# A change to a kernel

A Trainium2 kernel in Tile. Each change is traced through the code before it is run; then its result is given, and at the end why.

## The inputs

From the reference program:

~~~python
D_MODEL = 2048
BATCH = 1
SEQ = 256
DEPTH = 1
CHUNK = 64
N_MIXERS = 4
CONV_KERNEL = 31
LN_EPS = 1e-5
RWKV_HEAD_DIM = 64
RWKV_HEADS = D_MODEL // RWKV_HEAD_DIM
DECAY_LORA = 96
AAA_LORA = 96
GATE_LORA = 256
GN_EPS = 64e-5
SHORT_KERNEL = 3
FOX_HEAD_DIM = 128
FOX_HEADS = D_MODEL // FOX_HEAD_DIM
Q_BLOCK = 128
D_FF = 4 * D_MODEL
RMS_EPS = 1e-6
D_MIX = D_MODEL
D_POOL = D_MIX // 2
POOL_WINDOWS = (2, 4, 8, 16)
N_POOL_GROUPS = len(POOL_WINDOWS)
POOL_GROUP = D_POOL // N_POOL_GROUPS
D_ATTN = D_MIX - D_POOL
N_HEADS = 8
HEAD_DIM = D_ATTN // N_HEADS
IDX_HEADS = 16
IDX_DIM = 64
INDEXER_SCALE = (IDX_HEADS * IDX_DIM) ** -0.5
MAX_TOPK = 256
N_BUCKETS = 32
MAX_DISTANCE = 128
PEER_HEADS = 8
PEER_KEYS = 128
N_EXPERTS = PEER_KEYS * PEER_KEYS
PEER_QDIM = 256
PEER_HALF = PEER_QDIM // 2
PEER_TOPK = 16
PEER_CHUNK = 128
ALPHA = (2 * DEPTH) ** 0.25
BETA = (8 * DEPTH) ** -0.25
NEG_INF = -1e30
D_IN = sum(SPLIT_SIZES)
_drawn_inputs = setup_inputs
def setup_inputs(seed=0):
    out = dict(first_inputs(seed))
    for name, value in second_inputs(seed + 1).items():
        if name != "x":
            out[name + "_2"] = value
    return out
def setup_inputs(seed=0):
    import zlib
    import numpy as np
    out = dict(_drawn_inputs(seed))
    spreads = {}
    factors = {'norm1_g': 3.041,
     'cc_b_in': 3.117,
     'cc_ln_g': 2.944,
     'cc_ln_b': 3.298,
     'ln2_b_2': 2.79,
     'norm2_g': 3.358,
     'cc_dw_b': 3.354,
     'cc_b_out': 3.996}
    for name, (base, spread) in spreads.items():
        noise = np.random.default_rng([zlib.crc32(name.encode()), seed]).standard_normal(out[name].shape)
        drawn = base * np.exp(spread * noise) if base else spread * noise
        out[name] = __import__('jax').numpy.asarray(drawn.astype(out[name].dtype))
    for name, factor in factors.items():
        out[name] = (out[name] * factor).astype(out[name].dtype)
    return out
~~~

## The kernel

This version passes the check below. Parts that the changes do not touch are left out, as marked.

~~~python
import math
from contextlib import ExitStack, contextmanager
from functools import partial
import numpy as np
import concourse.bass as bass
import concourse.tile as tile
from concourse import mybir
from concourse._compat import with_exitstack
F32 = mybir.dt.float32
F32R = mybir.dt.float32r
BF16 = mybir.dt.bfloat16
U32 = mybir.dt.uint32
AF = mybir.ActivationFunctionType
OP = mybir.AluOpType
AX = mybir.AxisListType
T = 256
D = 2048
KT = 16
NEG = -1e30
GONE = -3e38
ALPHA = 2.0 ** 0.25
CAND = [(a, 16 // (a + 1)) for a in range(16)]
STARTS = [sum(n for _, n in CAND[:a]) for a in range(16)]
NCAND = sum(n for _, n in CAND)
NM = 4
NPOOL = {'X': 9, 'Y': 7, 0: 7, 1: 7, 15: 5}
NPE = {15: 12}
DIAG_AT = 13
EARLY = 1
NGX = 2
FINAL_POOL = 10
FINAL_ORDER = (0, 2, 10, 4, 6, 12, 8, 14)
FINAL_DVE = (8, 9)
APOOL = 2
WHOLE = (0, 1, 3, 5, 7, 9, 11, 13, 15)
PACE = (0, 0, 2, 6, 7, 7, 7, 7, 7, 7, 7, 7)
LO_GATE = (0, 1)
LO_FROM = 7
NORM_AT = (0.5, 1)
NDEF = 3
RANK_AT = ((3, 1), (3, 3), (4, 1), (4, 3), (5, 2), (6, 1), (7, 1))
LO_Q = (1, 0)
W_AT = ((2, 4, 6, 7), (1, 3, 5, 7))
SECOND_AT = (2, 2)
END_AT = (6, 1)
V_G1, V_G2, V_BIN, V_DWB, V_LNG, V_LNB, V_BOUT, V_FG, V_PS, V_L1G, V_L1B, V_L2G, V_L2B = \
    0, 16, 32, 64, 80, 96, 112, 128, 144, 152, 168, 184, 200
NV = 216
@with_exitstack
def tile_body(ctx: ExitStack, tc: tile.TileContext, xT, vec, dw, w_ccin, w_ccout, w_m1, w_m2,
              w_p, w_ki, pool_w, rel_bias, bucket, w_o, w_q, subk, w_u, w_v, out):
    nc = tc.nc
    PE, ACT, DVE, POOL = nc.tensor, nc.scalar, nc.vector, nc.gpsimd
    const = ctx.enter_context(tc.tile_pool(name="const", bufs=1))
    slots = ctx.enter_context(tc.tile_pool(name="slots", bufs=1))
    wpool = ctx.enter_context(tc.tile_pool(name="wpool", bufs=3))
    work = ctx.enter_context(tc.tile_pool(name="work", bufs=2))
    psum = ctx.enter_context(tc.tile_pool(name="psum", bufs=4, space=bass.MemoryType.PSUM))
    dram = ctx.enter_context(tc.tile_pool(name="dram", bufs=1, space=bass.MemoryType.DRAM))
    cur = [work]
    diag = {}
    @contextmanager
    def phase(name):
        with tc.tile_pool(name=name, bufs=2) as p:
            cur.append(p)
            yield p
            cur.pop()
    def slot(i, shape, dtype=F32, name="s"):
        return slots.tile(shape, dtype, name=f"{name}{i}", tag=f"S{i}", bufs=1)
    def pair(i, j):
        return [slot(i, [128, 8, 2, T], F32R, "A"), slot(j, [128, 8, 2, T], F32R, "A")]
    def aux(shape=None, name="aux"):
        return psum.tile(shape or [128, 512], F32, name=name, tag="aux", bufs=4)
    def bank():
        return psum.tile([128, 512], F32, name="mm", tag="mm", bufs=4)
    def wk(name, shape=None, dtype=F32, bufs=2, tag=None):
        return work.tile(shape or [128, T], dtype, name=name, tag=tag or name, bufs=bufs)
    def pk(name, shape=None, dtype=F32, bufs=2, tag=None):
        return cur[-1].tile(shape or [128, T], dtype, name=name, tag=tag or name, bufs=bufs)
    x = slot(0, [128, KT, T], name="x")
    raw0 = []
    for i in range(4):
        nc.sync.dma_start(x[:, 4 * i:4 * i + 4], xT[:, 4 * i:4 * i + 4])
        raw0.append(wpool.tile([128, 4, 256], F32, name="wraw", tag="wraw", bufs=5))
        nc.sync.dma_start(raw0[i], w_ccin[0, i])
    vc = const.tile([128, NV], F32, name="vc")
    nc.gpsimd.dma_start(vc, vec)
    dwt = const.tile([128, KT, 31], F32, name="dwt")
    nc.gpsimd.dma_start(dwt, dw)
    ones = const.tile([128, 128], F32, name="ones")
    POOL.memset(ones, 1.0)
    jp = const.tile([128, T], F32, name="jp")
    POOL.iota(jp, pattern=[[1, T]], base=0, channel_multiplier=-1, allow_small_or_imprecise_dtypes=True)
    ident = const.tile([128, 128], F32, name="ident")
    DVE.tensor_scalar(ident, jp[:, :128], 0.0, None, op0=OP.is_equal)
    iota = const.tile([128, 128], F32, name="iota")
    POOL.iota(iota, pattern=[[1, 128]], base=0, channel_multiplier=0, allow_small_or_imprecise_dtypes=True)
    def col(v, i):
        return vc[:, v + i:v + i + 1]
    def blk(b):
        return slice(128 * b, 128 * b + 128)
    def sub(eng, out_, a, b):
        return eng.tensor_tensor(out_, a, b, OP.subtract)
    lo_eng = [[DVE]]
    nchunk = [0]
    def split_w(src, n=256):
        raw = wpool.tile([128, 4, 256], F32, name="wraw", tag="wraw", bufs=5)
        nc.sync.dma_start(raw[:, :, :n] if n < 256 else raw, src)
        hi = wpool.tile([128, 4, 256], F32R, name="whi", tag="whi", bufs=4)
        lo = wpool.tile([128, 4, 256], F32R, name="wlo", tag="wlo", bufs=4)
        m = 128 if n < 256 else 256
        ACT.activation(hi[:, :, :m], raw[:, :, :m], AF.Copy)
        engs = lo_eng[0]
        sub(engs[nchunk[0] % len(engs)], lo[:, :, :m], raw[:, :, :m], hi[:, :, :m])
        nchunk[0] += 1
        return hi, lo, raw
    def mm3(ps, hi, lo, k, o, A, kt, fine=False):
        cs = blk(o)
        a = A[kt // 8][:, kt % 8]
        if fine:
            PE.matmul(ps[:, :T], hi[:, k, cs], a[:, 0], start=kt == 0, stop=False)
            PE.matmul(ps[:, :T], hi[:, k, cs], a[:, 1], start=False, stop=False)
        else:
            PE.matmul(ps, hi[:, k, cs], a, start=kt == 0, stop=False)
        PE.matmul(ps[:, :T], lo[:, k, cs], a[:, 0], start=False, stop=kt == KT - 1)
    def groups(srcs, A, evac, gis, fine=False, after=(), mid=None, mm=mm3):
        ps = [[bank(), bank()] for _ in gis]
        n = 0
        for c in range(4):
            w = []
            for s in srcs:
                with ExitStack() as behind:
                    if n > 2:
                        for i in after:
                            behind.enter_context(tc.issue_after(i.ins))
                    w.append(split_w(s[c]))
                n += 1
            if mid:
                mid(c)
            if c < 3:
                todo = [(i, o, k) for k in range(4) for i in range(len(gis)) for o in range(2)]
            else:
                todo = [(i, o, k) for i in range(len(gis)) for o in range(2) for k in range(4)]
            for j, (i, o, k) in enumerate(todo):
                if mid and 2 * j == len(todo):
                    mid(c + 0.5)
                mm(ps[i][o], w[i][0], w[i][1], k, o, A, 4 * c + k, fine)
        for i, g in enumerate(gis):
            for o in range(2):
                evac(2 * g + o, ps[i][o])
    def group(src, A, evac, gi, fine=False, mid=None):
        groups([src], A, evac, [gi], fine, mid=mid)
    def cross(ps, bias=None):
        c = wk("cross", bufs=3)
        if bias is None:
            ACT.activation(c, ps[:, T:], AF.Copy)
        else:
            ACT.activation(c, ps[:, T:], AF.Identity, bias=bias)
        return c
    def gathered(ps, dst, bias=None):
        c = cross(ps, bias)
        return DVE.tensor_tensor(dst, ps[:, :T], c, OP.add)
    def put_split(A, kt, src, eng=None):
        hi = A[kt // 8][:, kt % 8, 0]
        a = ACT.activation(hi, src, AF.Copy)
        return a, sub(eng or DVE, A[kt // 8][:, kt % 8, 1], src, hi)
    class Stat:
        def __init__(self, plain, n, two=False, late=2):
            self.two = two
            self.nlate = late
            self.kinds = (["s"] if plain else []) + ["q"]
            self.n = n
            self.acc = {}
            self.cnt = {k: 0 for k in self.kinds}
            self.late = {}
            self.ps = None
        def _add(self, k, ap):
            i = self.cnt[k]
            self.cnt[k] += 1
            if self.two:
                if i < 2:
                    self.acc[i] = ap
                else:
                    d = wk("acc" + "sq"[i % 2], bufs=1) if i < 4 else self.acc[i % 2]
                    if i % 2:
                        POOL.tensor_tensor(d, ap, self.acc[1], OP.add)
                    else:
                        DVE.tensor_tensor(d, ap, self.acc[0], OP.add)
                    self.acc[i % 2] = d
                if i == self.n - 1:
                    self.acc[k], self.late[k] = self.acc[0], [self.acc[1]]
            elif i >= self.n - self.nlate and i > 0:
                self.late.setdefault(k, []).append(ap)
            elif i == 0:
                self.acc[k] = ap
            else:
                d = wk("acc" + k, bufs=1) if i == 1 else self.acc[k]
                POOL.tensor_tensor(d, ap, self.acc[k], OP.add)
                self.acc[k] = d
        def add(self, ap, plain=True):
            if "s" in self.kinds and plain:
                self._add("s", ap)
            sq = wk("sq", bufs=4)
            ACT.activation(sq, ap, AF.Square)
            self._add("q", sq)
        def _sum(self, aps, last):
            seq = [(i * 2 + b, ap[k], b) for ap in aps for i, k in enumerate(self.kinds) for b in range(2)]
            for j, (c, ap, b) in enumerate(seq):
                PE.matmul(self.ps[:, c:c + 1], ap[:, blk(b)], ones[:, :1], start=self.ps_new,
                          stop=last and j == len(seq) - 1)
                self.ps_new = False
        def early(self, c=2):
            if c != 2:
                return
            self.ps = aux()
            self.ps_new = True
            self._sum([self.acc], False)
        def finish(self):
            late = [{k: v[j] for k, v in self.late.items()} for j in range(len(self.late.get("q", ())))]
            if self.ps is None:
                self.ps = aux()
                self.ps_new = True
                late.insert(0, self.acc)
            self._sum(late, True)
            return self.ps
    def small(name):
        return wk("t_" + name, [128, 2], bufs=2)
    def rsqrt2(v):
        s = small("sq")
        ACT.activation(s, v, AF.Sqrt)
        y = small("y")
        DVE.reciprocal(y, s)
        t = small("n")
        DVE.tensor_tensor(t, y, y, OP.mult)
        DVE.scalar_tensor_tensor(t, t, -0.5, v, op0=OP.mult, op1=OP.mult)
        r = small("r")
        DVE.scalar_tensor_tensor(r, t, 1.5, y, op0=OP.add, op1=OP.mult)
        return r
    def spread(ps, i, v):
        dg = wk("sq", [128, 2, 128], bufs=4)
        DVE.tensor_tensor(dg, ident[:, None, :].to_broadcast([128, 2, 128]),
                          v[:, :, None].to_broadcast([128, 2, 128]), OP.mult)
        PE.matmul(ps[:, 256 * i:256 * i + 256], ones, dg.rearrange("p b t -> p (b t)"), start=True, stop=True)
    def rms_scale(stat):
        ps = stat.finish()
        v = small("v")
        DVE.tensor_scalar(v, ps[:, :2], 1.0 / D, 1e-6, op0=OP.mult, op1=OP.add)
        return rsqrt2(v)
    class Layer:
        def __init__(self):
            self.st = Stat(True, KT)
            self.st.cnt["s"] = 0
            self.ps = None
            self.tiles = []
            self.nm = None
        def first(self, o, ap):
            self.tiles.append(ap)
            if o == NM - 1:
                self.ps = aux()
                for i, t in enumerate(self.tiles):
                    PE.matmul(self.ps[:, :T], ones, t, start=i == 0, stop=i == NM - 1)
                self.nm = wk("nm", bufs=1)
                ACT.activation(self.nm, self.ps[:, :T], AF.Copy, scale=-1.0 / (128 * NM))
                for t in self.tiles:
                    DVE.tensor_tensor(t, t, self.nm, OP.add)
                    self.st.add(t)
        def rest(self, ap, shifted=True):
            if not shifted:
                DVE.tensor_tensor(ap, ap, self.nm, OP.add)
            self.st.add(ap)
        def scales(self):
            ps = self.st.finish()
            m2 = small("m2")
            DVE.tensor_scalar(m2, ps[:, :2], 1.0 / D, None, op0=OP.mult)
            DVE.tensor_tensor(m2, m2, m2, OP.mult)
            v = small("v")
            DVE.tensor_scalar(v, ps[:, 2:4], 1.0 / D, 1e-5, op0=OP.mult, op1=OP.add)
            DVE.tensor_tensor(v, v, m2, OP.subtract)
            self.r = rsqrt2(v)
            self.sum = ps
        def spread(self):
            self.po = [aux(), aux()]
            spread(self.po[0], 0, self.r)
            dr = small("dr")
            DVE.scalar_tensor_tensor(dr, self.sum[:, :2], 1.0 / D, self.r, op0=OP.mult, op1=OP.mult)
            spread(self.po[1], 0, dr)
        def finish(self):
            self.scales()
            self.spread()
        def apply(self, ap, dst):
            DVE.tensor_tensor(dst, ap, self.po[0][:, :T], OP.mult)
            return DVE.tensor_tensor(dst, dst, self.po[1][:, :T], OP.subtract)
    gx = slot(7, [128, KT, T], name="gx")
    A = pair(1, 2)
    h = slot(6, [128, KT, T], name="h")
    conv = slot(3, [128, KT, T], name="conv")
    ln = Layer()
    lo_eng[0] = [POOL]
    def load_w(src):
        raw = wpool.tile([128, 4, 256], F32, name="wraw", tag="wraw", bufs=5)
        nc.sync.dma_start(raw, src)
        return raw
    def whole(raws, src, hold):
        for c in range(4):
            for k in range(4):
                kt = 4 * c + k
                for j in range(2):
                    PE.matmul(hold[j][:, :T], raws[c][:, k, blk(j)], src[:, kt], start=kt == 0, stop=kt == KT - 1)
    def halves(ws, hold):
        for c in range(4):
            hi, lo, _ = ws[c]
            for k in range(4):
                kt = 4 * c + k
                a = A[kt // 8][:, kt % 8]
                for j in range(2):
                    d = hold[j][:, :T]
                    PE.matmul(d, hi[:, k, blk(j)], a[:, 0], start=kt == 0, stop=False)
                    PE.matmul(d, hi[:, k, blk(j)], a[:, 1], start=False, stop=False)
                    PE.matmul(d, lo[:, k, blk(j)], a[:, 0], start=False, stop=kt == KT - 1)
    def ev_conv(o, ps, scale=None):
        sg = ring("sg", sgs)
        u = us[o % 3]
        val, gate = ps[0][:, :T], ps[1][:, :T]
        if scale is not None:
            DVE.tensor_tensor(sg, gate, scale, OP.mult)
            gate = sg
            v = ring("sg", sgs)
            DVE.tensor_tensor(v, val, scale, OP.mult)
            val = v
        ACT.activation(sg, gate, AF.Sigmoid, bias=col(V_BIN, 16 + o))
        DVE.scalar_tensor_tensor(u[:, 30:], val, col(V_BIN, o), sg, op0=OP.add, op1=OP.mult)
    def do_conv(o):
# ... lines 333 to 338 left out
        def w(k):
            return u[:, k:k + T], dwt[:, o, k:k + 1]
        p = None
        for k in range(npool):
# ... lines 343 to 347 left out
            else:
                ACT.activation(t, a, AF.Copy, scale=b)
                POOL.tensor_tensor(t, t, p, OP.add)
                p = t
        pe = None
# ... lines 353 to 382 left out
        if o >= NM:
            ln.rest(y, shifted=True)
    nr = slot(4, [128, KT, T], name="nr")
    nr = [nr[:, i] for i in range(KT)]
# ... lines 387 to 390 left out
    def ring(name, of):
        turn[name] += 1
        return of[turn[name] % len(of)]
    for u in us:
        POOL.memset(u[:, :30], 0.0)
    st = Stat(False, KT, two=True)
    for kt in range(KT):
        DVE.tensor_scalar(gx[:, kt], x[:, kt], col(V_G1, kt), None, op0=OP.mult)
# ... lines 399 to 412 left out
    for kt in range(KT):
        put_split(A, kt, h[:, kt], POOL if kt % 4 < APOOL else DVE)
    pre = raw7 = None
    for o in range(NGX, KT):
# ... lines 417 to 445 left out
    do_conv(KT - 1)
    lo_eng[0] = [POOL, DVE]
    ln.finish()
    A = pair(4, 5)
    behind = []
    for kt in range(KT):
# ... lines 452 to 461 left out
        fn(out=s)
        a, p = put_split(A, kt, s, POOL)
        if kt == 1:
            behind = [d, a, p]
    st = Stat(False, KT, late=0)
    A2 = pair(1, 2)
    def scaled_split(A, kt, src, g, eng=None):
        hi = A[kt // 8][:, kt % 8, 0]
        ACT.activation(hi, src, AF.Copy, scale=g)
        (eng or DVE).scalar_tensor_tensor(A[kt // 8][:, kt % 8, 1], src, g, hi, op0=OP.mult, op1=OP.subtract)
    def ev_ccout(o, ps):
        c = cross(ps, col(V_BOUT, o))
        DVE.tensor_tensor(x[:, o], ps[:, :T], x[:, o], OP.add)
        DVE.tensor_tensor(x[:, o], x[:, o], c, OP.add)
        scaled_split(A2, o, x[:, o], col(V_G2, o))
        st.add(x[:, o])
    groups([w_ccout[0], w_ccout[1]], A, ev_ccout, [0, 1], after=behind)
    lo_eng[0] = [DVE]
    for g in range(2, 8):
        group(w_ccout[g], A, ev_ccout, g)
    W = 384
    rb = slot(3, [128, 3, W], name="rb")
    nc.gpsimd.dma_start(rb[:32, 0, :8], rel_bias)
    nc.gpsimd.dma_start(rb[:32, 1], bucket)
    row8 = dram.tile([8, W], F32, name="row8")
    rows = dram.tile([128, 8 * W], F32, name="rows")
    ps = aux()
    PE.matmul(ps[:8, :W], rb[:32, 0, :8], rb[:32, 1], start=True, stop=True)
    ACT.activation(rb[:8, 2], ps[:8, :W], AF.Copy)
    nc.gpsimd.dma_start(row8[:, :], rb[:8, 2])
# ... lines 492 to 494 left out
    rB = wk("rB", bufs=1)
    def w1_pass(qt, mid=None):
        acts[qt] = pair(6, 7) if qt % 2 == 0 else pair(4, 5)
        def ev(o, ps):
            v = wk("nrm", bufs=3)
            gathered(ps, v)
            s = wk("sq", bufs=4)
            DVE.scalar_tensor_tensor(s, v, 0.0, v, op0=OP.max, op1=OP.mult)
            put_split(acts[qt], o, s)
        for g in range(8):
            group(w_m1[8 * qt + g], A2, ev, g, mid=mid if g == 0 else None)
    def w2_pass(qt, fin=None):
        def ev(o, ps):
            c = cross(ps)
            y = macc[:, o]
            if qt == 0:
                DVE.tensor_tensor(y, ps[:, :T], c, OP.add)
            else:
                DVE.tensor_tensor(y, ps[:, :T], y, OP.add)
                DVE.tensor_tensor(y, y, c, OP.add)
            if fin:
                fin(o, y)
        for g in range(8):
            group(w_m2[qt, g], acts[qt], ev, g)
    w1_pass(0)
    def scale2_mid(c):
        if c == 1:
            r = rms_scale(st)
            r2 = small("r2")
            DVE.tensor_tensor(r2, r, r, OP.mult)
            rps = aux()
            spread(rps, 0, r2)
            ACT.activation(rB, rps[:, :T], AF.Copy)
# ... lines 528 to 533 left out
    A = pair(1, 2)
    hf = slot(6, [128, KT, T], name="hf")
    st = Stat(False, KT, late=0)
    def fin(o, y):
        DVE.tensor_tensor(y, y, rB, OP.mult)
        DVE.tensor_tensor(x[:, o], x[:, o], y, OP.add)
        ACT.activation(hf[:, o], x[:, o], AF.Copy, scale=col(V_FG, o))
        put_split(A, o, hf[:, o])
        st.add(x[:, o])
# ... lines 543 to 546 left out
    rB = wk("rB", bufs=1)
    def to(dst):
        def ev(o, ps):
            d = dst[:, o]
            gathered(ps, d)
            DVE.tensor_tensor(d, d, rB, OP.mult)
        return ev
    rT = small("rT")
    def scale_mid(c):
        if c == 2:
            r = rms_scale(st)
            DVE.tensor_copy(rT, r)
            rps = aux()
            spread(rps, 0, r)
            ACT.activation(rB, rps[:, :T], AF.Copy)
    for g in range(4):
        group(w_p[16 + g], A, to(pl), g, mid=None if g else scale_mid)
    qiv = slot(7, [128, KT, T], name="qiv")
    qi, vt = qiv[:, :8], qiv[:, 8:].rearrange("p (b c) t -> p b (c t)", b=2)
    M0 = slot(4, [128, 8, 2, T], F32R, "M")
    def mixer(g):
        win = 2 << g
        rc = pk("rc", bufs=1)
        POOL.memset(rc, 1.0 / win)
        for t in range(win - 1):
            POOL.memset(rc[:, t:t + 1], 1.0 / (t + 1))
        pd = []
        for i in range(2):
            src = pl[:, 2 * g + i]
            a = pk("pa", [128, 16 + T], bufs=1)
            c = pk("pb", [128, 16 + T], bufs=1)
            POOL.memset(a[:, :16], 0.0)
            POOL.memset(c[:, :16], 0.0)
            ACT.activation(a[:, 16:], src, AF.Copy)
            now, nxt = a, c
# ... lines 582 to 597 left out
    with phase("pool"):
        for g in range(4):
            group(w_p[g], A, to(qi), g)
            mixer(g)
    bl = slot(0, [128, 2, 8, T], name="bl")
# ... lines 603 to 609 left out
    def y_split(o):
        if o % 7 == 0:
            n = min(7, KT - o)
            t = slot((3, 7, 0)[o // 7], [128, n, 516], F32R, "ys")
            for i, v in enumerate((V_L1G, V_L1B)):
# ... lines 615 to 622 left out
    def ev_o(o, ps):
# ... lines 624 to 639 left out
        if o == NM - 1:
            for kt in range(NM):
                y_split(kt)
            for kt in range(NM, KT):
                DVE.scalar_tensor_tensor(hf[:, kt], hf[:, kt], ALPHA, ln.nm, op0=OP.mult, op1=OP.add)
    def mix_first(mid):
        groups([w_o[0], w_o[1]], M, ev_o, [0, 1], mid=mid)
    with phase("attn"):
        ki = lg[:, 4]
# ... lines 649 to 661 left out
        for kt in range(KT):
            POOL.tensor_tensor(hf[:, kt], hf[:, kt], rB, OP.mult)
        scs = [index[:, 0], index[:, 1]]
        addm = [pk("am") for _ in range(2)]
        def index_heads(b, hp):
# ... lines 667 to 669 left out
            for s in range(2):
                pr = slice(64 * s, 64 * s + 64)
                PE.matmul(ps[s][:, :nk], qi[pr, hp, blk(b)], ki[pr, :nk], start=True, stop=True)
            for s in range(2):
                rl = pk("rl", tag="x2", bufs=2)
# ... lines 675 to 680 left out
        def select(b):
            nk = 128 * (b + 1)
            sc, am = scs[b], addm[b]
            cm = index[:, 2]
            DVE.tensor_scalar(cm[:, :nk], jp[:, :nk], 128.0 * b, NEG, op0=OP.is_gt, op1=OP.mult)
            DVE.tensor_tensor(sc[:, :nk], sc[:, :nk], cm[:, :nk], OP.add)
            for rnd in range(8):
                m8 = pk("m8", [128, 8])
                DVE.max(m8, sc[:, :nk])
                DVE.match_replace(sc[:, :nk], m8, sc[:, :nk], GONE)
            DVE.tensor_scalar(am[:, :nk], sc[:, :nk], -2e38, NEG, op0=OP.is_gt, op1=OP.mult)
            DVE.tensor_tensor(am[:, :nk], am[:, :nk], cm[:, :nk], OP.add)
        for g in range(4):
            group(w_p[4 + g], A, to(qT), g)
            index_heads(0, 2 * g)
            index_heads(0, 2 * g + 1)
        select(0)
        for g in range(4):
            group(w_p[8 + g], A, to(kT), g)
            index_heads(1, 2 * g)
            index_heads(1, 2 * g + 1)
        select(1)
        M1 = slot(5, [128, 8, 2, T], F32R, "M")
        M = [M0, M1]
        def group_tok(src, gi, mid):
            ps = [bank(), bank()]
            for c in range(4):
                hi, lo, _ = split_w(src[c])
                mid(c)
                for k in range(4):
                    kt = 4 * c + k
                    for b in range(2):
                        a = A[kt // 8][:, kt % 8]
                        PE.matmul(ps[b][:, :T], a[:, 0, blk(b)], hi[:, k], start=kt == 0, stop=False)
                        PE.matmul(ps[b][:, :T], a[:, 0, blk(b)], lo[:, k], start=False, stop=False)
                        PE.matmul(ps[b][:, :T], a[:, 1, blk(b)], hi[:, k], start=False, stop=kt == KT - 1)
            for b in range(2):
                ACT.activation(vt[:, b, 256 * gi:256 * gi + 256], ps[b][:, :T], AF.Copy, scale=rT[:, b:b + 1])
        def logits(b, hd):
            nk = 128 * (b + 1)
            ps = aux()
            PE.matmul(ps[:, :nk], qT[:, hd, blk(b)], kT[:, hd, :nk], start=True, stop=True)
            bm = pk("bm", tag="x1")
            POOL.tensor_tensor(bm[:, :nk], bias[:, hd, T - nk:], addm[b][:, :nk], OP.add)
            DVE.scalar_tensor_tensor(lg[:, hd, :nk], ps[:, :nk], 128.0 ** -0.5, bm[:, :nk], op0=OP.mult, op1=OP.add)
        def softmax(b, h0, h1):
# ... lines 727 to 738 left out
        def turn_p(b, hd):
            pt = aux([128, 2, 128])
            for j in range(b + 1):
                PE.transpose(pt[:, j], lg[:, hd, blk(j)], ident)
            pTs[b, hd] = pT = qi[:, 2 * (hd % 4) + b].rearrange("p (j t) -> p j t", j=2)
            ACT.activation(pT[:, :b + 1], pt[:, :b + 1], AF.Copy)
        def pv(b, hd):
            pT = pTs.pop((b, hd))
            po = aux()
            for j in range(b + 1):
                PE.matmul(po[:, :128], vt[:, j, blk(hd)], pT[:, j], start=j == 0, stop=j == b)
            hi = M1[:, hd, 0, blk(b)]
            o32 = wk("nrm", bufs=3)[:, :128]
            ACT.activation(o32, po[:, :128], AF.Copy)
            ACT.activation(hi, o32, AF.Copy)
            DVE.tensor_tensor(M1[:, hd, 1, blk(b)], o32, hi, OP.subtract)
# ... lines 755 to 763 left out
                    turn_p(1, hd)
                elif step == 4:
                    pv(1, hd)
            if step == 2:
                softmax(1, 2 * g, 2 * g + 2)
        def mid_tok(g):
            def mid(c):
                if g == 0:
                    logits(0, 2 * c)
                    logits(0, 2 * c + 1)
                else:
                    if c < 3:
                        heads(g - 1, c)
                    if c < 2 and g > 1:
                        heads(g - 2, 3 + c)
            return mid
        for g in range(4):
            group_tok(w_p[12 + g], g, mid_tok(g))
            if g == 0:
                softmax(0, 0, 8)
        def mid_o(c):
            if c == 0:
                heads(2, 3)
                heads(3, 0)
                heads(3, 1)
                heads(3, 2)
                heads(2, 4)
            if c == 1:
                heads(3, 3)
                heads(3, 4)
        mix_first(mid_o)
    route_pool = phase("route")
    route_pool.__enter__()
    skt = pk("skt", [128, 2, 128], bufs=1)
    nc.gpsimd.dma_start(skt, subk)
    for g in range(2, 8):
        if g == 7:
            lo_eng[0] = [DVE]
        group(w_o[g], M, ev_o, g, g == 7, ln.st.early if g == 7 else None)
    pq = slot(4, [128, KT, T], name="pq")
    def hck(ap):
        return ap.rearrange("p (h c k) -> p h c k", c=2, k=16)
    def hk(ap):
        return ap.rearrange("p (h k) -> p h k", k=16)
    def rank_head(hd):
        for b in range(2):
            ps = aux([128, 2, 128])
            for c in range(2):
                PE.matmul(ps[:, c], pq[:, 2 * hd + c, blk(b)], skt[:, c], start=True, stop=True)
            s = pk("s", [128, 2, 128], bufs=2)
            ACT.activation(s, ps, AF.Copy)
            v, ix = hck(zt(b, "v")), hck(zt(b, "ix").bitcast(U32))
            for c in range(2):
                v0, v1 = v[:, hd, c, :8], v[:, hd, c, 8:]
                DVE.max(v0, s[:, c])
                DVE.max_index(ix[:, hd, c, :8], v0, s[:, c])
                t = pk("tmr", [128, 128])
                DVE.match_replace(t, v0, s[:, c], GONE)
                DVE.max(v1, t)
                DVE.max_index(ix[:, hd, c, 8:], v1, t)
    def ev_q(o, ps):
        gathered(ps, pq[:, o])
    def mm_y(ps, hi, lo, k, o, A, kt, fine):
        t = ys[kt // 7][:, kt % 7]
        PE.matmul(ps[:, :260], hi[:, k, blk(o)], t[:, :260], start=kt == 0, stop=False)
        PE.matmul(ps[:, :T], hi[:, k, blk(o)], t[:, 260:], start=False, stop=False)
        PE.matmul(ps[:, :258], lo[:, k, blk(o)], t[:, :258], start=False, stop=kt == KT - 1)
    def ev_qy(o, ps):
        e = wk("t_e", [128, 4], bufs=4)
        ACT.activation(e, ps[:, T:260], AF.Copy)
        DVE.tensor_tensor(e[:, :2], e[:, :2], e[:, 2:], OP.add)
        DVE.tensor_scalar(e[:, :1], e[:, :1], -1.0, None, op0=OP.mult)
        v = wk("nrm", bufs=3)
        DVE.tensor_tensor(v, ps[:, :T], wide[0], OP.mult)
        DVE.scalar_tensor_tensor(v, wide[1], e[:, :1], v, op0=OP.mult, op1=OP.add)
        ACT.activation(pq[:, o], v, AF.Identity, bias=e[:, 1:2])
    def norm_mid(c):
        if c == NORM_AT[0]:
            ln.scales()
        if c == NORM_AT[1]:
            ln.spread()
            for i in range(2):
                w = wk(("nm", "accs")[i], bufs=1)
                ACT.activation(w, ln.po[i][:, :T], AF.Copy)
                wide.append(w)
    wide = []
    lo_eng[0] = [DVE, POOL]
    groups([w_q[0], w_q[1]], None, ev_qy, [0, 1], mid=norm_mid, mm=mm_y)
    for g in range(2, NDEF):
        groups([w_q[g]], None, ev_qy, [g], mm=mm_y)
    z1 = slot(3, [128, 2, 2048], name="z1")
    z2 = slot(7, [128, 2, 128, 16], name="z2")
    big = z2[:, 0]
    z2f = z2[:, 1].rearrange("p a b -> p (a b)")
    R = z2f[:, :768].rearrange("p (c t) -> p c t", c=3)
    lay = {}
    at = 0
    for n, w in (("v", 256), ("ixf", 256), ("best", 128), ("tr", 384), ("pf", 128), ("pa", 128), ("pb", 128),
                 ("ix", 256), ("pos", 128)):
        lay[n] = (at, w)
        at += w
    def zt(b, n):
        o, w = lay[n]
        return z1[:, b, o:o + w]
    st16 = z2f[:, 1424:1439]
    ln16 = z2f[:, 1440:1455]
    for j in range(1, 16):
        POOL.memset(st16[:, j - 1:j], float(STARTS[j]))
        POOL.memset(ln16[:, j - 1:j], float(CAND[j - 1][1]))
    H = pair(1, 2)
    for kt in range(KT):
        s = hf[:, kt]
        ln.apply(s, s)
        ACT.activation(s, s, AF.Identity, bias=col(V_L1B, kt), scale=col(V_L1G, kt))
        put_split(H, kt, s, DVE if kt % 3 == 0 else POOL)
    lo_eng[0] = [(POOL, DVE)[j] for j in LO_Q]
    for g in range(NDEF, 8):
        def mid(c):
            if (g, c) in RANK_AT:
                rank_head(RANK_AT.index((g, c)))
        group(w_q[g], H, ev_q, g, mid=mid)
    rank_head(7)
    route_pool.__exit__(None, None, None)
    def route(b):
        v, ixf = hck(zt(b, "v")), hck(zt(b, "ixf"))
        POOL.tensor_copy(zt(b, "ixf"), zt(b, "ix").bitcast(U32))
        cd = z2f[:, 1024:1024 + 8 * NCAND].rearrange("p (h c) -> p h c", h=8)
        for a in range(8):
            n = CAND[a][1]
            DVE.tensor_tensor(cd[:, :, STARTS[a]:STARTS[a] + n], v[:, :, 1, :n],
                              v[:, :, 0, a:a + 1].to_broadcast([128, 8, n]), OP.add)
        DVE.tensor_tensor(cd[:, :, STARTS[8]:], v[:, :, 0, 8:], v[:, :, 1, 0:1].to_broadcast([128, 8, 8]), OP.add)
        best = hk(zt(b, "best"))
        pos = hk(zt(b, "pos").bitcast(U32))
        for hd in range(8):
            t = pk("tmr2", [128, NCAND])
            DVE.max(best[:, hd, :8], cd[:, hd])
            DVE.max_index(pos[:, hd, :8], best[:, hd, :8], cd[:, hd])
            DVE.match_replace(t, best[:, hd, :8], cd[:, hd], GONE)
            DVE.max(best[:, hd, 8:], t)
            DVE.max_index(pos[:, hd, 8:], best[:, hd, 8:], t)
        pf, pa, pb = zt(b, "pf"), zt(b, "pa"), zt(b, "pb")
        tr = zt(b, "tr").rearrange("p (c r) -> p c r", c=3)
        DVE.tensor_copy(pf, zt(b, "pos").bitcast(U32))
        DVE.tensor_tensor(big[:, :, :15], pf[:, :, None].to_broadcast([128, 128, 15]),
                          st16[:, None, :].to_broadcast([128, 128, 15]), OP.is_ge)
        DVE.tensor_reduce(pa, big[:, :, :15], axis=AX.X, op=OP.add)
        DVE.tensor_tensor(big[:, :, :15], big[:, :, :15], ln16[:, None, :].to_broadcast([128, 128, 15]), OP.mult)
        DVE.tensor_reduce(pb, big[:, :, :15], axis=AX.X, op=OP.add)
        DVE.tensor_tensor(pb, pf, pb, OP.subtract)
        for c, p in ((0, pa), (1, pb)):
            DVE.tensor_tensor(big, p[:, :, None].to_broadcast([128, 128, 16]),
                              iota[:, None, :16].to_broadcast([128, 128, 16]), OP.is_equal)
            b4 = big.rearrange("p (h k) j -> p h k j", h=8)
            DVE.tensor_tensor(b4, b4, ixf[:, :, c, None, :].to_broadcast([128, 8, 16, 16]), OP.mult)
            DVE.tensor_reduce(tr[:, c], big, axis=AX.X, op=OP.add)
        g3 = hk(tr[:, 2])
        DVE.tensor_tensor(g3, best, best[:, :, 0:1].to_broadcast([128, 8, 16]), OP.subtract)
        ACT.activation(tr[:, 2], tr[:, 2], AF.Exp)
        sm = pk("sm", [128, 8])
        DVE.tensor_reduce(sm, g3, axis=AX.X, op=OP.add)
        DVE.reciprocal(sm, sm)
        DVE.tensor_tensor(g3, g3, sm[:, :, None].to_broadcast([128, 8, 16]), OP.mult)
    def route_end(b):
        tr = zt(b, "tr").rearrange("p (c r) -> p c r", c=3)
        ps = aux([128, 3, 128])
        for i in range(3):
            tc.keep_in_program_order(PE.transpose(ps[:, i], tr[:, i], ident))
        ACT.activation(R[:, :, blk(b)], ps, AF.Copy)
    Gd = dram.tile([8, 128, 128, 32], F32, name="Gd")
    wide4 = [128, 4, 128]
    spare = []
    gates = {}
    gs = []
    def gate_prep(n):
        if not spare:
            more = slot(3, [128, 8, 4, 128], name="hot")
            flat = big.rearrange("p a b -> p (a b)").rearrange("p (n a b) -> p n a b", n=4, a=4)
            spare.extend(flat[:, i] for i in range(4))
            spare.extend(more[:, i] for i in range(8))
        o1, o2 = spare[2 * (n % 6):2 * (n % 6) + 2]
        for i in range(4):
            t = slice(4 * n + i, 4 * n + i + 1)
            DVE.tensor_scalar(o1[:, i], iota, R[:, 0, t], R[:, 2, t], op0=OP.is_equal, op1=OP.mult)
            DVE.tensor_scalar(o2[:, i], iota, R[:, 1, t], None, op0=OP.is_equal)
        gates[n] = o1, o2
    def gate_fire(n):
        if n % 8 == 0:
            gs.append(slot(4 + n // 8 % 2, [128, 128, 32], name="gs"))
        o1, o2 = gates.pop(n)
        ps = aux(wide4)
        for i in range(4):
            PE.matmul(ps[:, i], o1[:, i], o2[:, i], start=True, stop=True)
        t = 4 * (n % 8)
        ACT.activation(gs[-1][:, :, t:t + 4].rearrange("p c t -> p t c"), ps, AF.Copy)
        if n % 8 == 7:
            nc.gpsimd.dma_start(Gd[n // 8], gs[-1])
    act, wts, acc = {}, {}, []
    ASLOT = [6, 0, 3]
    lnf = Layer()
    def u_group(b, g, mid=None):
        if g == 0:
            act[b] = slot(ASLOT[b % 3], [128, KT, T], name="act")
        def ev(o, ps):
            v = wk("nrm", bufs=3)
            last[0] = gathered(ps, v)
            ACT.activation(act[b][:, o], v, AF.Gelu)
        group(w_u[8 * b + g], H, ev, g, mid=mid)
    gts = {}
    last = [None]
    def g_load(b, q):
        gt = pk("gt", [128, 8, 4, 32], bufs=1)
        nc.gpsimd.dma_start(gt, Gd[:, :, 16 * b + 4 * q:16 * b + 4 * q + 4].rearrange("c p j t -> p c j t"))
        gts[b, q] = gt
    def w_make(b, q):
        if q == 0:
            wts[b] = pair(1, 2) if b == 6 else pair(4, 5)
        gt = gts.pop((b, q))
        for i in range(4):
            o = 4 * q + i
            w = wk("sq", bufs=4)
            with tc.issue_after(last[0].ins):
                DVE.tensor_tensor(w.rearrange("p (c t) -> p c t", c=8),
                                  act[b][:, o].rearrange("p (c t) -> p c t", c=8), gt[:, :, i], OP.mult)
            put_split(wts[b], o, w)
        if (b, q) != (7, 3):
            g_load(b + (q == 3), (q + 1) % 4)
    def v_group(b, g):
        if b == 0 and g == 0:
            acc.append(slot(7, [128, KT, T], name="acc"))
        def ev(o, ps):
            z = acc[0][:, o]
            if b == 7 and o >= KT - 2:
                DVE.tensor_tensor(z, ps[:, :T], z, OP.add)
                lnf.rest(z)
                return
            c = cross(ps)
            if b == 0:
                DVE.tensor_tensor(z, ps[:, :T], c, OP.add)
                for i in range(2):
                    DVE.scalar_tensor_tensor(z, H[o // 8][:, o % 8, i], ALPHA, z, op0=OP.mult, op1=OP.add)
            else:
                DVE.tensor_tensor(z, ps[:, :T], z, OP.add)
                last[0] = DVE.tensor_tensor(z, z, c, OP.add)
            if b == 7:
                lnf.first(o, z) if o < NM else lnf.rest(z)
                if o == NM - 1:
                    for kt in range(NM, KT):
                        POOL.tensor_tensor(acc[0][:, kt], acc[0][:, kt], lnf.nm, OP.add)
        group(w_v[b, g], wts[b], ev, g, b == 7 and g == 7, lnf.st.early if b == 7 and g == 7 else None)
    with phase("gate"):
        lo_eng[0] = [POOL]
        def second(c):
            if c == SECOND_AT[1]:
                route_end(0)
                route(1)
        route(0)
        u_group(0, 0)
        for g in range(1, 4):
            u_group(0, g, second if g == SECOND_AT[0] else None)
        made = [0, 0]
        ripe = [0]
        for i in range(4, 16):
            if i == LO_FROM:
                lo_eng[0] = [(POOL, DVE)[j] for j in LO_GATE]
            goal = PACE[i - 4]
            def mid(c, base=made[0], goal=goal, i=i):
                if (i, c) == END_AT:
                    route_end(1)
                to = base + goal * (c + 1) // 4
                while made[1] < ripe[0]:
                    gate_fire(made[1])
                    made[1] += 1
                ripe[0] = made[0]
                while made[0] < to:
                    gate_prep(made[0])
                    made[0] += 1
            u_group(i // 8, i % 8, mid)
        while made[1] < made[0]:
            gate_fire(made[1])
            made[1] += 1
    lo_eng[0] = [DVE]
    with phase("out"):
        g_load(0, 0)
        for i in range(6):
            for g in range(8):
                u_group(i + 2, g)
                if g in W_AT[min(i, 1)]:
                    w_make(i, W_AT[min(i, 1)].index(g))
            if i < 5:
                for g in range(8):
                    v_group(i, g)
        for i in range(5, 8):
            for g in range(8):
                v_group(i, g)
                if i < 7 and g % 2 == 1:
                    w_make(i + 1, g // 2)
    z = acc[0]
    lnf.finish()
    wide = [wk("nm", bufs=1), wk("accs", bufs=1)]
    for i in range(2):
        ACT.activation(wide[i], lnf.po[i][:, :T], AF.Copy)
    for kt in FINAL_ORDER:
        y = z[:, kt:kt + 2]
        eng = DVE if kt < FINAL_POOL else POOL
        for w, op in zip(wide, (OP.mult, OP.subtract)):
            tc.keep_in_program_order(eng.tensor_tensor(y, y, w[:, None].to_broadcast([128, 2, T]), op))
        for k in (kt, kt + 1):
            if k in FINAL_DVE:
                DVE.tensor_scalar(z[:, k], z[:, k], col(V_L2G, k), col(V_L2B, k), op0=OP.mult, op1=OP.add)
            else:
                tc.keep_in_program_order(
                    ACT.activation(z[:, k], z[:, k], AF.Identity, bias=col(V_L2B, k), scale=col(V_L2G, k)))
        nc.sync.dma_start(out[:, kt:kt + 2], y)
def rows_skew(rows, W):
    a = rows[:, :]
    return bass.AP(tensor=a.tensor, offset=a.offset + 127, ap=[[8 * W - 1, 128], [W, 8], [1, T]])
def bcast_rows(row8, W):
    a = row8[:, :]
    return bass.AP(tensor=a.tensor, offset=a.offset, ap=[[0, 128], [1, 8 * W]])
def bucket_const():
    W = 384
    d = np.maximum(255 - np.arange(W), 0)
    dm = np.maximum(d, 1).astype(np.float32)
    large = 16 + (np.log(dm / np.float32(16)) / np.float32(math.log(8.0)) * np.float32(16)).astype(np.int32)
    bkt = np.where(d < 16, d, np.minimum(large, 31))
    return (np.arange(32)[:, None] == bkt[None, :]).astype(np.float32)
def lay_out(inp):
    c = np.ascontiguousarray
    def wk(w):
        K, N = w.shape
        return c(w.reshape(K // 512, 4, 128, N // 256, 256).transpose(3, 0, 2, 1, 4))
    def cols(v):
        return np.asarray(v).reshape(-1, 128).T
    a = {k: np.asarray(v) for k, v in inp.items()}
    o = {}
    o["xT"] = c(a["x"][0].T.reshape(16, 128, 256).transpose(1, 0, 2))
    o["vec"] = c(np.concatenate([cols(v) for v in (
        a["norm1_g"], a["norm2_g"], a["cc_b_in"], a["cc_dw_b"], a["cc_ln_g"], a["cc_ln_b"], a["cc_b_out"],
        a["final_g"], a["pool_scale_2"], a["ln1_g_2"], a["ln1_b_2"], a["ln2_g_2"], a["ln2_b_2"])], axis=1))
    o["dw"] = c(a["cc_dw"][0].reshape(31, 16, 128).transpose(2, 1, 0))
    w = a["cc_w_in"][0].reshape(2048, 2, 16, 128).transpose(0, 2, 1, 3).reshape(2048, 4096)
    o["w_ccin"] = wk(w)
    o["w_ccout"] = wk(a["cc_w_out"][0])
    o["w_m1"] = wk(a["mlp_w1"][0])
    o["w_m2"] = c(a["mlp_w2"][0].reshape(4, 4, 4, 128, 8, 256).transpose(0, 4, 1, 3, 2, 5))
    w = a["w_in_2"][0]
    o["w_p"] = wk(np.concatenate([w[:, 4096:5120], w[:, 1024:4096], w[:, :1024]], axis=1))
    ki = w[:, 5120:5184]
    w = np.concatenate([ki] + [w[:, 5184:]] * 4, axis=1)
    o["w_ki"] = c(w.reshape(4, 4, 128, 128).transpose(0, 2, 1, 3))
    o["pool_w"] = c(a["pool_w_2"][0].reshape(4, 2, 128, 256).transpose(2, 0, 1, 3))
    o["rel_bias"] = a["rel_bias_2"]
    o["bucket"] = bucket_const()
    o["w_o"] = wk(a["w_out_2"][0])
    o["w_q"] = wk(a["peer_wq_2"][0])
    o["subk"] = c(a["peer_subkeys_2"][0].transpose(2, 0, 1))
    o["w_u"] = c(a["peer_u_2"][0].reshape(128, 64, 2, 4, 4, 128).transpose(1, 3, 5, 4, 2, 0)
                 .reshape(64, 4, 128, 4, 256))
    o["w_v"] = c(a["peer_v_2"][0].reshape(128, 8, 4, 4, 8, 256).transpose(1, 4, 2, 0, 3, 5))
    return o
ORDER = ["xT", "vec", "dw", "w_ccin", "w_ccout", "w_m1", "w_m2", "w_p", "w_ki", "pool_w", "rel_bias",
         "bucket", "w_o", "w_q", "subk", "w_u", "w_v"]
def kernel(**inputs):
    import concourse.bacc as _bacc
    from concourse.bass_utils import run_bass_kernel_spmd as _run
    nc = _bacc.Bacc("TRN2", target_bir_lowering=False, num_devices=1)
    arrays = lay_out(inputs)
    args = [nc.dram_tensor(n, arrays[n].shape, mybir.dt.from_np(arrays[n].dtype), kind="ExternalInput").ap()
            for n in ORDER]
    args.append(nc.dram_tensor("out", (128, KT, T), F32, kind="ExternalOutput").ap())
    with tile.TileContext(nc) as tc:
        tile_body(tc, *args)
    r = _run(nc, [arrays], core_ids=[0])
    o = np.asarray(r.results[0]["out"])
    return np.ascontiguousarray(o.transpose(1, 0, 2).reshape(2048, 256).T)[None]
~~~

## The check

Each version is built for the chip and then run in the instruction-level simulator with its race detector on. The run must end, and the outputs must be finite and agree with the reference within bounds. A version can fail by a data race, a semaphore race, a deadlock, NaN or inf, wrong values, a read of memory that it has not written, or a refusal by the build. The simulator fills memory that was never written with NaN and refuses most reads of bytes that still belong to an earlier tile. Tile gives a tile its slot at its first write; tiles of one tag take their slots in the order in which the code first writes them, while other ready work may be reordered; a deadlock over slots is found when the kernel is built.

## Change 1, to the kernel above

~~~diff
--- before.py
+++ after.py
@@ -33,16 +33,14 @@
 FINAL_DVE = (8, 9)
 APOOL = 2
 WHOLE = (0, 1, 3, 5, 7, 9, 11, 13, 15)
-PACE = (0, 0, 2, 6, 7, 7, 7, 7, 7, 7, 7, 7)
-LO_GATE = (0, 1)
-LO_FROM = 7
+PACE = (0, 0, 0, 0, 0, 0, 0, 4, 7, 7, 7, 8, 8, 8, 8, 7)
+LO_FROM = 8
 NORM_AT = (0.5, 1)
 NDEF = 3
 RANK_AT = ((3, 1), (3, 3), (4, 1), (4, 3), (5, 2), (6, 1), (7, 1))
 LO_Q = (1, 0)
 W_AT = ((2, 4, 6, 7), (1, 3, 5, 7))
-SECOND_AT = (2, 2)
-END_AT = (6, 1)
+END_AT = ((4, 1), (7, 0))
 V_G1, V_G2, V_BIN, V_DWB, V_LNG, V_LNB, V_BOUT, V_FG, V_PS, V_L1G, V_L1B, V_L2G, V_L2B = \
     0, 16, 32, 64, 80, 96, 112, 128, 144, 152, 168, 184, 200
 NV = 216
@@ -961,14 +959,17 @@
     act, wts, acc = {}, {}, []
     ASLOT = [6, 0, 3]
     lnf = Layer()
-    def u_group(b, g, mid=None):
+    def u_group(b, g, mid=None, fine=False):
         if g == 0:
             act[b] = slot(ASLOT[b % 3], [128, KT, T], name="act")
         def ev(o, ps):
+            if fine:
+                ACT.activation(act[b][:, o], ps[:, :T], AF.Gelu)
+                return
             v = wk("nrm", bufs=3)
             last[0] = gathered(ps, v)
             ACT.activation(act[b][:, o], v, AF.Gelu)
-        group(w_u[8 * b + g], H, ev, g, mid=mid)
+        group(w_u[8 * b + g], H, ev, g, fine, mid=mid)
     gts = {}
     last = [None]
     def g_load(b, q):
@@ -1013,24 +1014,18 @@
         group(w_v[b, g], wts[b], ev, g, b == 7 and g == 7, lnf.st.early if b == 7 and g == 7 else None)
     with phase("gate"):
         lo_eng[0] = [POOL]
-        def second(c):
-            if c == SECOND_AT[1]:
-                route_end(0)
-                route(1)
         route(0)
-        u_group(0, 0)
-        for g in range(1, 4):
-            u_group(0, g, second if g == SECOND_AT[0] else None)
+        route(1)
         made = [0, 0]
         ripe = [0]
-        for i in range(4, 16):
+        for i in range(16):
             if i == LO_FROM:
-                lo_eng[0] = [(POOL, DVE)[j] for j in LO_GATE]
-            goal = PACE[i - 4]
-            def mid(c, base=made[0], goal=goal, i=i):
-                if (i, c) == END_AT:
-                    route_end(1)
-                to = base + goal * (c + 1) // 4
+                lo_eng[0] = [DVE]
+            def mid(c, base=made[0], i=i):
+                for b in range(2):
+                    if (i, c) == END_AT[b]:
+                        route_end(b)
+                to = base + PACE[i] * min(c + 1, 4) // 4
                 while made[1] < ripe[0]:
                     gate_fire(made[1])
                     made[1] += 1
@@ -1038,7 +1033,7 @@
                 while made[0] < to:
                     gate_prep(made[0])
                     made[0] += 1
-            u_group(i // 8, i % 8, mid)
+            u_group(i // 8, i % 8, mid, True)
         while made[1] < made[0]:
             gate_fire(made[1])
             made[1] += 1
~~~

### Trace

1. Hunks in order.
 - Constants: PACE becomes 16 entries, LO_GATE and SECOND_AT go, LO_FROM is 8, and END_AT holds two pairs. These set the emission points of `route_end`, `gate_prep` and `gate_fire`.
 - `u_group`: a `fine` flag. Its evacuation reads only `ps[:, :T]` and runs Gelu straight from the PSUM "mm" tile into `act[b]`. `group` receives `fine`.
 - Gate phase start: `second` goes, and `route(1)` runs right after `route(0)`. This touches z1 (S3), z2 (S7), and the pool tags `tmr2` and `sm`.
 - Loop over 16 groups: a mid for each, both `route_end` calls placed by END_AT, `lo_eng` set to `[DVE]` from group 8, and the clamp `min(c + 1, 4)`.
 - Call: `u_group(i // 8, i % 8, mid, True)`.

2. Does the new PACE still make all gates? There are seven zeros at indices 0 to 6, then 4 at 7, then 7, 7, 7, 8, 8, 8, 8, 7 at 8 to 15. That is 16 entries, and the sum is 4 + 21 + 32 + 7 = 64. Each gate covers 4 tokens, so 256 tokens and 8 stores into `Gd[n // 8]`. The old list also sums to 64 (2 + 6 + 56). The mids come at c = 0, 0.5, ..., 3, 3.5.
 - For 8: `8 * min(c+1,4) // 4` gives 2, 3, 4, 5, 6, 7, 8, 8. Unclamped, 3.5 would give 9, so the clamp is what keeps the total at 64.
 - For 7: 1, 2, 3, 4, 5, 6, 7, 7. For 4: 1, 1, 2, 2, 3, 3, 4, 4.
 - `base=made[0]` is bound at each definition, after the previous group has reached its goal. The float `to` serves only in a comparison. The count holds.

3. Can `gate_prep(n)` overwrite a one-hot pair before `gate_fire(n-6)` is emitted? The pair is `spare[2 * (n % 6):...]`. A mid first fires up to `ripe[0]`, which was set in the previous mid before that mid's preps. Unfired after any mid is therefore what this mid and the previous one prepared. The largest case is c = 0 then 0.5 at pace 8: 2 + 1 = 3. Across a boundary, c = 3.5 adds 0 and then c = 0 adds 2. Three is below six, so pair n is always fired in code before it is rewritten, and Tile orders the write after the matmul's read. The `while made[1] < made[0]` loop flushes the tail.

4. Does `gate_prep(0)` come before R is full or while z1 is alive? At i = 7, c = 0 the mid runs `if (i, c) == END_AT[b]` first, and (7, 0) equals END_AT[1]. So `route_end(1)` is emitted, and then `to` = 1 and `gate_prep(0)`. `route_end(0)` was emitted at (4, 1). Both halves of R are written before any `R[:, 0, t]` read, under the same name. The tile "hot" shares S3 with z1. z1's last reader in code is the transpose of `tr` in `route_end(1)`, and "hot" is first written by `gate_prep(2)`, since preps 0 and 1 use the four pieces of `big`. `big` is last used by `route(1)`, emitted earlier. The slot order z1, hot, act[2] is that of the writes. Closed by the `route_end(b)` line standing before the prep loop.

5. Does `route(1)` before `route_end(0)` destroy block 0's results? `route_end(0)` reads only `zt(0, "tr")`, that is `z1[:, 0, ...]`; `route(1)` writes `z1[:, 1, ...]` through `zt(1, ...)`. Shared storage is `big`, `cd`, `st16` and `ln16`. NCAND is 16+8+5+4+3+2+2+2+8 = 50, so `cd` covers 1024 to 1424 of z2f, st16 begins at 1424, and R ends at 768. `cd` and `big` are rewritten only after `route(0)`'s reads, by tracked dependencies. The `tr` of block 0, its Exp gates included, stays whole until (4, 1). The layout closes this.

6. Does `fine` compute the whole product? `mm3` with fine issues hi·a0 with `start=kt == 0`, hi·a1, and lo·a0 with `stop=kt == KT - 1`, all into `ps[:, :T]`. The normal path puts hi·a1 into `ps[:, T:]`, which `gathered` adds. In fine mode nothing writes `ps[:, T:]`, and the new `ev` returns before `gathered` would read it. Each o has its own bank tile, 512 fp32 columns, so one accumulation group per bank, as the Trainium skill's PSUM page wants: the first matmul clears the bank's bits and the rest add. The k order in chunk 3 is `for o ... for k`, and kt = 0 is first for both o. Values agree up to fp32 summation order.

7. Is Gelu from PSUM legal? The skill gives ScalarE PSUM reads of any dtype at an element-aligned address. The source is fp32 at column 0 and the destination fp32 in SBUF. Tile serializes the ACT read after the bank's matmuls, and a reused bank waits for it. `act[0]` takes S6 from hf, whose last readers are the `put_split(H, ...)` lines before the phase; `act[1]` takes S0 from the last ys tile. Both are as ordered before.

8. `last[0]` is no longer set in the gate phase. Could `issue_after(last[0].ins)` meet None? The first `w_make` is in phase "out" at i = 0, g = 2 (`W_AT[0]` starts at 2). By then `u_group(2, 0)` to `u_group(2, 2)` ran with `fine=False`, and `group` calls `evac` before returning, so `last[0] = gathered(ps, v)` has executed. Closed there. `g_load(0, 0)` reads nothing from `last`.

9. Removed names: `second`, LO_GATE and SECOND_AT have no other printed use. `group(src, A, evac, gi, fine=False, mid=None)` accepts `fine` fifth. `i` is bound by default, and `b` is local to `mid`.

10. Could slots or pinned transposes deadlock? `route_end` pins its PE transposes in program order on PE, and they read the results of the DVE routing of each block. That routing needs `tmr2` (2 buffers, released by its own DVE readers), POOL's copy into `ixf`, and ACT's Exp; none needs a later PE result. The mids for i = 0 to 6 add no DVE work, evacuations there are ACT only, and lo runs on POOL. From group 8 the lo subtract is on DVE with preps. A prep waits for an earlier fire, whose PE matmul waits for its already emitted prep and an aux bank freed by ACT. `wlo` has 4 buffers, freed by matmuls already emitted. The gs tiles alternate S4 and S5: S4 follows pq, whose readers ended in `rank_head(7)`, and each later one waits for a `Gd` store already emitted. After the flush, `wts` takes 4 and 5. No cycle appears.

11. SBUF growth: no new tile or tag enters, and the gate phase holds the same `tmr2` and `sm`, so there is nothing to sum. The partly omitted helpers run outside the gate phase and are not altered.

12. Weighing. The riskiest accesses are the early `route(1)` over storage shared with block 0, and the first prep in the same mid as `route_end(1)`. The first closes by `zt(b, n)` indexing z1 by b, the second by the `route_end` loop preceding `gate_prep`. The PSUM read is limited to the half that fine matmuls write. No fault was found; the remaining doubt is in scheduling around the pinned transposes. The forecast is a pass.

Verdict before the run: it passes the check (chance of passing: 90 in 100).

### Result

The version passed the check. It also gave the right result on a Trainium2 chip.

## Why change 1 passed

A near version deadlocked:

~~~text
DeadlockException: Deadlock detected!
Tile hot3_16078 (needed by I-16168, InstTensorScalarPtr from kernel.py::945) is waiting for a slot of tag 'S3' of pool 'slots' (bufs=1); all of that tag's slots are held by z13_14173.
Tile nrm_18307 (needed by I-18310, InstTensorTensor from kernel.py::160) is waiting for a slot of tag 'nrm' (without tag= or offset=, a tile's tag is its name) of pool 'work' (bufs=3); all of that tag's slots are held by nrm_18202, nrm_18207, nrm_18302.
[cut]
~~~

From that version to this one:

~~~diff
--- before.py
+++ after.py
@@ -41,5 +41,5 @@
 LO_Q = (1, 0)
 W_AT = ((2, 4, 6, 7), (1, 3, 5, 7))
-END_AT = ((4, 1), (8, 1))
+END_AT = ((4, 1), (7, 0))
 V_G1, V_G2, V_BIN, V_DWB, V_LNG, V_LNB, V_BOUT, V_FG, V_PS, V_L1G, V_L1B, V_L2G, V_L2B = \
     0, 16, 32, 64, 80, 96, 112, 128, 144, 152, 168, 184, 200
~~~

The easiest place to break is S3 changing hands from `z1` to `more = slot(3, [128, 8, 4, 128], name="hot")`, with `bufs=1`. `z1` keeps S3 until its last reader is done: the transposes of `tr[:, i]` in `route_end(1)`. Preps 0 and 1 use the four pieces of `big`, so hot's first write is in `gate_prep(2)`, emitted at group 7, c = 2. `(7, 0)` in END_AT puts `route_end(1)` ahead of every prep, since `if (i, c) == END_AT[b]` stands before the prep loop.

The near version had `(8, 1)`. There prep 2 wanted S3 in group 7, while z1's last readers were emitted a group later. The message names that pair: hot3_16078, needed by a TensorScalarPtr, waits for S3, held by z13_14173.

The closing edge is likely the `aux` tag: `gate_fire(2)`, emitted at group 7, c = 3, first-writes an aux tile with matmuls that need hot, and the aux tile of `route_end(1)` comes later in code, so it cannot overtake. The `nrm` wait is likely a knock-on, as the fine evacuations take no `nrm`. The rule on first-write order is given with the check; the S3 pair comes from the message.

The trace in hindsight. Step 4 decided it: it placed `route_end(1)` before `gate_prep(0)` at (7, 0) and hot's first write in prep 2, which is the order the near version reversed. Step 10 asked about deadlock and treated aux only as freed by ACT, without its first-write order, the likely second edge. Recounts agree: PACE sums to 64, at most three pairs are unfired, NCAND is 50, and `cd` ends at 1424. One detail of step 10 is off: the first gs tile in S5 follows `M1`, the last tile printed there, and not a `Gd` store; the readers of `M1` are the earlier `w_o` groups, so nothing turned on it. The pass settles step 12's doubt about scheduling around the pinned transposes for this order of emission. Step 11 leaned on left-out helpers for nothing that mattered.

To carry over. When a change moves emission points around a handover of a `bufs=1` slot, check that every last reader of the old tile is emitted before the new tile's first write, and before anything that needs the new tile and would queue ahead of that reader on another tag.
